# 32×32 block-tiled matmuls for the 16-to-32 merge of the GDN triangular inverse, with a smaller mask applied after the first product

A Trainium2 kernel in Tile, reviewed for correctness before it was run.

## The reference

~~~python
import math
import jax
import jax.numpy as jnp
from jax import lax
import numpy as np
D_MODEL = 1024
BATCH = 1
SEQ = 1024
DEPTH = 1
N_META = 16
CHUNK = 64
EPS = 1e-6
HG_HEADS = 4
HG_DIM = 128
HG_WIDTH = HG_HEADS * HG_DIM
GD_HEADS = 4
GD_DK = 128
GD_DV = 128
CONV_W = 4
N_GROUPS = 4
EXPERTS_PER_GROUP = 8
N_EXPERTS = N_GROUPS * EXPERTS_PER_GROUP
TOP_K_FINE = 2
D_FF_EXPERT = 512
MOE_BLOCK = 128
PROJ_SIZES = (HG_WIDTH, HG_WIDTH, HG_WIDTH, HG_WIDTH,
              GD_HEADS * GD_DK, GD_HEADS * GD_DK, GD_HEADS * GD_DV, GD_HEADS * GD_DV,
              GD_HEADS, GD_HEADS, D_MODEL, D_MODEL)
D_PROJ = sum(PROJ_SIZES)
kernel_name = 'hybrid_hgrn2_gdn_hmoe_block'
def rmsnorm(x, g):
    xf = x.astype(jnp.float32)
    y = xf * lax.rsqrt(jnp.mean(xf * xf, axis=-1, keepdims=True) + EPS) * g.astype(jnp.float32)
    return y.astype(x.dtype)
def head_rmsnorm(o, g):
    return o * lax.rsqrt(jnp.mean(o * o, axis=-1, keepdims=True) + EPS) * g.astype(jnp.float32)
def l2norm(t):
    return t * lax.rsqrt(jnp.sum(t * t, axis=-1, keepdims=True) + EPS)
def causal_depthwise_conv(x, w):
    return lax.conv_general_dilated(
        x, w[:, None, :].astype(x.dtype), window_strides=(1,), padding=[(CONV_W - 1, 0)],
        dimension_numbers=('NWC', 'WIO', 'NWC'), feature_group_count=x.shape[-1])
def run_chunked(step, state0, seqs):
    bsz, length = seqs[0].shape[:2]
    n_chunks = (length - N_META) // CHUNK
    state, out_meta = step(state0, tuple(s[:, :N_META] for s in seqs))
    real = tuple(jnp.moveaxis(s[:, N_META:].reshape(bsz, n_chunks, CHUNK, *s.shape[2:]), 1, 0) for s in seqs)
    _, out_real = lax.scan(step, state, real)
    out_real = jnp.moveaxis(out_real, 0, 1).reshape(bsz, n_chunks * CHUNK, *out_real.shape[3:])
    return jnp.concatenate([out_meta, out_real], axis=1)
def hgrn2_chunk(S, inp):
    q, k, v, logf = inp
    C = q.shape[1]
    b = jnp.cumsum(logf, axis=1)
    incl = jnp.tril(jnp.ones((C, C), dtype=bool))
    decay = jnp.exp(jnp.where(incl[None, :, :, None, None], b[:, :, None] - b[:, None, :], -jnp.inf))
    attn = jnp.einsum('bthk,bshk,btshk->bhts', q, k, decay)
    o = jnp.einsum('bthk,bhkv->bthv', q * jnp.exp(b), S) + jnp.einsum('bhts,bshv->bthv', attn, v)
    b_end = b[:, -1:]
    S_new = jnp.exp(b_end[:, 0])[..., None] * S + jnp.einsum('bshk,bshv->bhkv', k * jnp.exp(b_end - b), v)
    return S_new, o
def gdn_chunk(S, inp):
    q, k, v, beta, g = inp
    C = q.shape[1]
    q, k, v = (t.transpose(0, 2, 1, 3) for t in (q, k, v))
    beta = beta.transpose(0, 2, 1)
    G = jnp.cumsum(g, axis=1).transpose(0, 2, 1)
    incl = jnp.tril(jnp.ones((C, C), dtype=bool))
    strict = jnp.tril(jnp.ones((C, C), dtype=bool), -1)
    ratio = jnp.exp(jnp.where(incl, G[..., :, None] - G[..., None, :], -jnp.inf))
    L = jnp.where(strict, beta[..., :, None] * ratio * jnp.einsum('bhtk,bhsk->bhts', k, k), 0.0)
    rhs = jnp.concatenate([beta[..., None] * v, (beta * jnp.exp(G))[..., None] * k], axis=-1)
    sol = lax.linalg.triangular_solve(jnp.eye(C, dtype=L.dtype) + L, rhs,
                                      left_side=True, lower=True, unit_diagonal=True)
    u0, w = sol[..., :GD_DV], sol[..., GD_DV:]
    u = u0 - jnp.einsum('bhtk,bhkv->bhtv', w, S)
    attn = jnp.einsum('bhtk,bhsk->bhts', q, k) * ratio
    o = jnp.exp(G)[..., None] * jnp.einsum('bhtk,bhkv->bhtv', q, S) + jnp.einsum('bhts,bhsv->bhtv', attn, u)
    G_end = G[..., -1:]
    S_new = jnp.exp(G_end)[..., None] * S + jnp.einsum('bhsk,bhsv->bhkv', k * jnp.exp(G_end - G)[..., None], u)
    return S_new, o.transpose(0, 2, 1, 3)
def token_mixer(h, lb, w_in, conv_w, A_log, dt_bias, hg_norm_g, gd_norm_g, hg_up, gd_up, w_out):
    f32 = jnp.float32
    bsz, length, _ = h.shape
    idx = []
    acc = 0
    for s in PROJ_SIZES[:-1]:
        acc += s
        idx.append(acc)
    proj = h @ w_in.astype(h.dtype)
    hq, hf, hi, hg, gq, gk, gv, gz, gbeta, ga, pre_ga, pre_gb = jnp.split(proj, idx, axis=-1)
    def heads(t, n_h, d):
        return t.reshape(bsz, length, n_h, d)
    fgate = lb + (1.0 - lb) * jax.nn.sigmoid(hf.astype(f32))
    q_a = heads(jax.nn.silu(hq.astype(f32)), HG_HEADS, HG_DIM)
    k_a = heads(1.0 - fgate, HG_HEADS, HG_DIM)
    logf = heads(jnp.log(fgate), HG_HEADS, HG_DIM)
    v_a = heads(hi.astype(f32), HG_HEADS, HG_DIM)
    S0a = jnp.zeros((bsz, HG_HEADS, HG_DIM, HG_DIM), f32)
    o_a = run_chunked(hgrn2_chunk, S0a, (q_a, k_a, logf and v_a, logf) if False else (q_a, k_a, v_a, logf))
    o_a = head_rmsnorm(o_a, hg_norm_g) * jax.nn.silu(heads(hg.astype(f32), HG_HEADS, HG_DIM))
    o_a = o_a.reshape(bsz, length, HG_WIDTH).astype(h.dtype)
    qkv = jax.nn.silu(causal_depthwise_conv(jnp.concatenate([gq, gk, gv], axis=-1), conv_w)).astype(f32)
    cq, ck, cv = jnp.split(qkv, [GD_HEADS * GD_DK, 2 * GD_HEADS * GD_DK], axis=-1)
    q_b = l2norm(heads(cq, GD_HEADS, GD_DK)) * (GD_DK ** -0.5)
    k_b = l2norm(heads(ck, GD_HEADS, GD_DK))
    v_b = heads(cv, GD_HEADS, GD_DV)
    beta = jax.nn.sigmoid(gbeta.astype(f32))
    g = -jnp.exp(A_log.astype(f32)) * jax.nn.softplus(ga.astype(f32) + dt_bias.astype(f32))
    S0b = jnp.zeros((bsz, GD_HEADS, GD_DK, GD_DV), f32)
    o_b = run_chunked(gdn_chunk, S0b, (q_b, k_b, v_b, beta, g))
    o_b = head_rmsnorm(o_b, gd_norm_g) * jax.nn.silu(heads(gz.astype(f32), GD_HEADS, GD_DV))
    o_b = o_b.reshape(bsz, length, GD_HEADS * GD_DV).astype(h.dtype)
    merged = (jax.nn.sigmoid(pre_ga) * (o_a @ hg_up.astype(h.dtype))
              + jax.nn.sigmoid(pre_gb) * (o_b @ gd_up.astype(h.dtype)))
    return merged @ w_out.astype(h.dtype)
def hierarchical_moe(h, rg_w, rg_b, re_w, re_b, w_gate, w_up, w_down):
    bsz, length, d = h.shape
    T = bsz * length
    xf = h.reshape(T, d)
    g_logits = (xf @ rg_w.astype(h.dtype)).astype(jnp.float32) + rg_b.astype(jnp.float32)
    g_prob = jax.nn.softmax(g_logits, axis=-1)
    grp = jnp.argmax(g_logits, axis=-1)
    p_grp = jnp.take_along_axis(g_prob, grp[:, None], axis=-1)
    e_logits = ((xf @ re_w.astype(h.dtype)).astype(jnp.float32) + re_b.astype(jnp.float32))
    e_logits = e_logits.reshape(T, N_GROUPS, EXPERTS_PER_GROUP)
    sel = jnp.take_along_axis(e_logits, grp[:, None, None], axis=1)[:, 0]
    top_p, top_i = lax.top_k(jax.nn.softmax(sel, axis=-1), TOP_K_FINE)
    weights = p_grp * top_p / jnp.sum(top_p, axis=-1, keepdims=True)
    expert_ids = grp[:, None] * EXPERTS_PER_GROUP + top_i
    A = T * TOP_K_FINE
    e_flat = expert_ids.reshape(A).astype(jnp.int32)
    tok_flat = jnp.repeat(jnp.arange(T, dtype=jnp.int32), TOP_K_FINE)
    w_flat = weights.reshape(A)
    order = jnp.argsort(e_flat)
    e_s, tok_s, w_s = e_flat[order], tok_flat[order], w_flat[order]
    counts = jnp.bincount(e_flat, length=N_EXPERTS)
    start = jnp.cumsum(counts) - counts
    padded = ((counts + MOE_BLOCK - 1) // MOE_BLOCK) * MOE_BLOCK
    pend = jnp.cumsum(padded)
    pstart = pend - padded
    dest = pstart[e_s] + (jnp.arange(A, dtype=jnp.int32) - start[e_s])
    n_blocks = -(-A // MOE_BLOCK) + N_EXPERTS
    P = n_blocks * MOE_BLOCK
    row_tok = jnp.full((P,), T, dtype=jnp.int32).at[dest].set(tok_s)
    x_ext = jnp.concatenate([xf, jnp.zeros((1, d), xf.dtype)], axis=0)
    x_buf = x_ext[row_tok].reshape(n_blocks, MOE_BLOCK, d)
    blk_expert = jnp.clip(jnp.searchsorted(pend, jnp.arange(n_blocks) * MOE_BLOCK, side='right'), 0, N_EXPERTS - 1)
    def expert_block(args):
        xb, e = args
        a = xb @ w_gate[e].astype(xb.dtype)
        u = xb @ w_up[e].astype(xb.dtype)
        return (jax.nn.silu(a) * u) @ w_down[e].astype(xb.dtype)
    y_buf = lax.map(expert_block, (x_buf, blk_expert)).reshape(P, d)
    y_s = (y_buf[dest].astype(jnp.float32) * w_s[:, None]).astype(h.dtype)
    out = jnp.zeros((T, d), h.dtype).at[tok_s].add(y_s)
    return out.reshape(bsz, length, d)
def setup_inputs(seed: int = 0) -> dict:
    key = jax.random.key(seed)
    ks = jax.random.split(key, 24)
    f32 = jnp.float32
    nrm = lambda k, shape, scale: jax.random.normal(k, shape, f32) * scale
    dt = jnp.exp(jax.random.uniform(ks[7], (DEPTH, GD_HEADS), f32, math.log(1e-3), math.log(1e-1)))
    return {
        'x': nrm(ks[0], (BATCH, SEQ, D_MODEL), 1.0),
        'meta_tokens': nrm(ks[1], (N_META, D_MODEL), 1.0),
        'hg_lb_logits': nrm(ks[2], (DEPTH + 1, HG_WIDTH), 0.5),
        'norm_mix_g': 1.0 + nrm(ks[3], (DEPTH, D_MODEL), 0.01),
        'w_in': nrm(ks[4], (DEPTH, D_MODEL, D_PROJ), D_MODEL ** -0.5),
        'gd_conv_w': nrm(ks[5], (DEPTH, CONV_W, 2 * GD_HEADS * GD_DK + GD_HEADS * GD_DV), CONV_W ** -0.5),
        'gd_A_log': jnp.log(jax.random.uniform(ks[6], (DEPTH, GD_HEADS), f32, 1.0, 16.0)),
        'gd_dt_bias': dt + jnp.log(-jnp.expm1(-dt)),
        'hg_norm_g': 1.0 + nrm(ks[8], (DEPTH, HG_DIM), 0.01),
        'gd_norm_g': 1.0 + nrm(ks[9], (DEPTH, GD_DV), 0.01),
        'hg_up': nrm(ks[10], (DEPTH, HG_WIDTH, D_MODEL), HG_WIDTH ** -0.5),
        'gd_up': nrm(ks[11], (DEPTH, GD_HEADS * GD_DV, D_MODEL), (GD_HEADS * GD_DV) ** -0.5),
        'w_out': nrm(ks[12], (DEPTH, D_MODEL, D_MODEL), D_MODEL ** -0.5),
        'norm_ffn_g': 1.0 + nrm(ks[13], (DEPTH, D_MODEL), 0.01),
        'router_group_w': nrm(ks[14], (DEPTH, D_MODEL, N_GROUPS), D_MODEL ** -0.5),
        'router_group_b': nrm(ks[15], (DEPTH, N_GROUPS), 0.01),
        'router_expert_w': nrm(ks[16], (DEPTH, D_MODEL, N_EXPERTS), D_MODEL ** -0.5),
        'router_expert_b': nrm(ks[17], (DEPTH, N_EXPERTS), 0.01),
        'w_gate': nrm(ks[18], (DEPTH, N_EXPERTS, D_MODEL, D_FF_EXPERT), D_MODEL ** -0.5),
        'w_up': nrm(ks[19], (DEPTH, N_EXPERTS, D_MODEL, D_FF_EXPERT), D_MODEL ** -0.5),
        'w_down': nrm(ks[20], (DEPTH, N_EXPERTS, D_FF_EXPERT, D_MODEL), D_FF_EXPERT ** -0.5),
        'final_norm_g': 1.0 + nrm(ks[21], (D_MODEL,), 0.01),
    }
def reference(x, meta_tokens, hg_lb_logits, norm_mix_g, w_in, gd_conv_w, gd_A_log, gd_dt_bias,
              hg_norm_g, gd_norm_g, hg_up, gd_up, w_out, norm_ffn_g, router_group_w, router_group_b,
              router_expert_w, router_expert_b, w_gate, w_up, w_down, final_norm_g):
    bsz = x.shape[0]
    meta = jnp.broadcast_to(meta_tokens[None].astype(x.dtype), (bsz, N_META, x.shape[-1]))
    h = jnp.concatenate([meta, x], axis=1)
    lb_table = jnp.cumsum(jax.nn.softmax(hg_lb_logits.astype(jnp.float32), axis=0), axis=0)
    for l in range(DEPTH):
        h = h + token_mixer(rmsnorm(h, norm_mix_g[l]), lb_table[l], w_in[l], gd_conv_w[l], gd_A_log[l],
                            gd_dt_bias[l], hg_norm_g[l], gd_norm_g[l], hg_up[l], gd_up[l], w_out[l])
        h = h + hierarchical_moe(rmsnorm(h, norm_ffn_g[l]), router_group_w[l], router_group_b[l],
                                 router_expert_w[l], router_expert_b[l], w_gate[l], w_up[l], w_down[l])
    h = rmsnorm(h, final_norm_g)
    return h[:, N_META:]
_drawn_inputs = setup_inputs
def setup_inputs(seed=0):
    import zlib
    import numpy as np
    out = dict(_drawn_inputs(seed))
    spreads = {}
    factors = {'norm_mix_g': 13.736,
     'hg_norm_g': 37.228,
     'gd_norm_g': 31.992,
     'router_group_b': 64.0,
     'router_expert_b': 32.584,
     'final_norm_g': 30.106,
     'norm_ffn_g': 8.0,
     'router_group_w': 3.304,
     'router_expert_w': 3.322,
     'w_gate': 3.111,
     'w_up': 2.895,
     'w_down': 2.9}
    for name, (base, spread) in spreads.items():
        noise = np.random.default_rng([zlib.crc32(name.encode()), seed]).standard_normal(out[name].shape)
        drawn = base * np.exp(spread * noise) if base else spread * noise
        out[name] = jnp.asarray(drawn.astype(out[name].dtype))
    for name, factor in factors.items():
        out[name] = (out[name] * factor).astype(out[name].dtype)
    return out
~~~

## The kernel before

This version passed the check below.

Parts that the change does not touch are left out, as marked.

~~~python
import math
from contextlib import ExitStack
import concourse.bass as bass
import concourse.tile as tile
from concourse import mybir
from concourse.masks import make_identity
from concourse._compat import with_exitstack
F32 = mybir.dt.float32
F32R = mybir.dt.float32r
I32 = mybir.dt.int32
I8 = mybir.dt.int8
AF = mybir.ActivationFunctionType
ALU = mybir.AluOpType
AX = mybir.AxisListType
PSUM = bass.MemoryType.PSUM
DRAM = bass.MemoryType.DRAM
P = 128
SEQ = 1024
NM = 16
T = SEQ + NM
D = 1024
KD = D // P
NH = 4
NC = SEQ // P
EPS = 1e-6
E_CONST = math.e
@with_exitstack
def block_kernel(ctx, tc, x, meta_tokens, hg_lb_logits, norm_mix_g, w_in, gd_conv_w, gd_A_log, gd_dt_bias,
# ... lines 29 to 33 left out
    V = nc.vector
    x2 = x[0]
    w_in2 = w_in[0]
    const = ctx.enter_context(tc.tile_pool(name="const", bufs=1))
    rst = ExitStack()
    cb = rst.enter_context(tc.tile_pool(name="cb", bufs=1))
    psp = ctx.enter_context(tc.tile_pool(name="psp", bufs=3, space=PSUM))
    psr = ctx.enter_context(tc.tile_pool(name="psr", bufs=5, space=PSUM))
    dr = ctx.enter_context(tc.tile_pool(name="dr", bufs=1, space=DRAM))
    def pj(name="pj"):
        return psp.tile([P, 512], F32, name=name, tag="pj")
    def pr(name="pr"):
        return psr.tile([P, 512], F32, name=name, tag="pr")
    ident = const.tile([P, P], F32, name="ident")
    make_identity(nc, ident)
    def split(hi, lo, src, eng=V):
        act(out=hi, in_=src, func=AF.Copy)
        return eng.tensor_tensor(out=lo, in0=src, in1=hi.bitcast(F32), op=ALU.subtract)
    def rowbc(ap, n):
        return bass.AP(tensor=ap.tensor, offset=ap.offset, ap=[[0, P], [1, n]])
    econst = const.tile([P, 1], F32, name="econst")
    V.memset(econst, E_CONST)
    mhalf = const.tile([P, 1], F32, name="mhalf")
    V.memset(mhalf, -0.5)
    phalf = cb.tile([P, 1], F32, name="phalf")
    V.memset(phalf, 0.5)
    def pexp(o, i):
        nc.gpsimd.tensor_tensor(o, econst[:i.shape[0]].to_broadcast(list(i.shape)), i, op=ALU.pow)
    v_dr = dr.tile([T, 512], F32, name="v_dr")
    al_dr = dr.tile([NH, SEQ], F32, name="al_dr")
    eg_dr = dr.tile([NH, SEQ], F32, name="eg_dr")
    am_dr = dr.tile([NH, NM], F32, name="am_dr")
    mix = ctx.enter_context(tc.tile_pool(name="mix", bufs=1, side="right"))
    wp = ctx.enter_context(tc.tile_pool(name="wp", bufs=2, side="right"))
    xhs = [mix.tile([P, KD // 2, T], F32R, name=f"xh{g}", tag=f"xh{g}") for g in range(2)]
    xl = mix.tile([P, KD, T], F32R, name="xl", tag="xl")
    gab = cb.tile([P, 9, 8], F32, name="gab")
    V.memset(gab[:, 0], 0.0)
    with tc.tile_pool(name="vw", bufs=1, side="right") as vw:
        gmix = vw.tile([P, D], F32, name="gmix")
        vws = []
        def vload(j):
            wr = vw.tile([P, KD, 260], F32, name="vwr", tag="vwr", bufs=2)
# ... lines 77 to 79 left out
            wh = vw.tile([P, KD, 260], F32R, name=f"vwh{j}")
            wl = vw.tile([P, KD, 260], F32R, name=f"vwl{j}")
# ... lines 82 to 84 left out
        for c in chunks:
# ... lines 86 to 88 left out
            xt = vw.tile([P, D], F32, name="xt", tag="xt", bufs=3)
# ... lines 90 to 93 left out
            sq = vw.tile([P, D], F32, name="sq", tag="sq", bufs=2)
            ss = vw.tile([P, 1], F32, name="ss", tag="ss", bufs=4)
            act(out=sq[:n], in_=xt[:n], func=AF.Square, accum_out=ss[:n])
            V.tensor_scalar(ss[:n], ss[:n], 1.0 / D, EPS, op0=ALU.mult, op1=ALU.add)
            rs = vw.tile([P, 1], F32, name="rs", tag="rs", bufs=4)
            nc.gpsimd.tensor_tensor(rs[:n], ss[:n], mhalf[:n], op=ALU.pow)
            xn = vw.tile([P, D], F32, name="xn", tag="xn", bufs=2)
# ... lines 101 to 110 left out
        for c in chunks:
            n = NM if c == 0 else P
            t0 = 0 if c == 0 else NM + (c - 1) * P
            vt = vw.tile([P, 512], F32, name="vt", tag="vt", bufs=2)
            for j in range(2):
                wh, wl = vws[j]
                ps = pj("vps")
                for k in range(KD):
# ... lines 119 to 121 left out
                    nc.tensor.matmul(ps[:n, 0:260], b, wh[:, k], start=False, stop=(k == KD - 1))
                act(out=vt[:n, j * 256:(j + 1) * 256], in_=ps[:n, 0:256], func=AF.Copy)
                act(out=gab[:n, c, j * 4:(j + 1) * 4], in_=ps[:n, 256:260], func=AF.Copy)
            nc.sync.dma_start(out=v_dr[t0:t0 + n], in_=vt[:n])
        pi = vw.tile([P, 1], I32, name="pi")
        nc.gpsimd.iota(pi, pattern=[[0, 1]], base=0, channel_multiplier=1)
        ji = vw.tile([P, P], I32, name="ji")
        nc.gpsimd.iota(ji, pattern=[[1, P]], base=0, channel_multiplier=0)
        masks = {}
        for m in (1, 2, 4, 8, 16):
            sh = m.bit_length()
            a = vw.tile([P, P], I32, name=f"mka{m}", tag="mka")
            b = vw.tile([P, 1], I32, name=f"mkb{m}", tag="mkb")
            V.tensor_scalar(a, ji, sh, None, op0=ALU.logical_shift_right)
            V.tensor_scalar(b, pi, sh, None, op0=ALU.logical_shift_right)
            af = vw.tile([P, P], F32, name=f"mkaf{m}", tag="mkaf")
            bf = vw.tile([P, 1], F32, name=f"mkbf{m}", tag="mkbf")
            V.tensor_copy(af, a)
            V.tensor_copy(bf, b)
            V.tensor_scalar(af, af, bf, None, op0=ALU.is_equal)
            a2 = vw.tile([P, P], I32, name=f"mkc{m}", tag="mka")
            b2 = vw.tile([P, 1], I32, name=f"mkd{m}", tag="mkb")
            V.tensor_scalar(a2, ji, sh - 1, None, op0=ALU.logical_shift_right)
            V.tensor_scalar(b2, pi, sh - 1, None, op0=ALU.logical_shift_right)
            cf = vw.tile([P, P], F32, name=f"mkcf{m}", tag="mkcf")
            df = vw.tile([P, 1], F32, name=f"mkdf{m}", tag="mkdf")
            V.tensor_copy(cf, a2)
            V.tensor_copy(df, b2)
            V.tensor_scalar(cf, cf, df, None, op0=ALU.is_gt)
            if m == 16:
                mf = cb.tile([P, P], F32, name="mask16f")
                V.tensor_tensor(mf, af, cf, op=ALU.mult)
                masks["16f"] = mf
            mk = cb.tile([P, P // 2], I8, name=f"mask{m}")
            rh = lambda a: a.rearrange("p (b a m) -> p b a m", a=2, m=m)[:, :, 1, :]
            V.tensor_tensor(mk.rearrange("p (b m) -> p b m", m=m), rh(af), rh(cf), op=ALU.mult)
            masks[m] = mk
    stg = cb.tile([72, P], F32, name="stg")
    V.memset(stg, 0.0)
    nc.sync.dma_start(out=stg[0:48], in_=gd_conv_w[0].rearrange("w (j p) -> (w j) p", p=P))
    nc.sync.dma_start(out=stg[48:56], in_=hg_lb_logits.rearrange("r (j p) -> (r j) p", p=P))
    nc.sync.dma_start(out=stg[56:57], in_=hg_norm_g)
    nc.sync.dma_start(out=stg[57:58], in_=gd_norm_g)
    nc.sync.dma_start(out=stg[64:72], in_=norm_ffn_g.rearrange("r (j p) -> (r j) p", p=P))
    pst = pr("pst")
    nc.tensor.transpose(out=pst[:, 0:72], in_=stg, identity=ident[0:72, 0:72])
    cols = const.tile([P, 72], F32, name="cols")
    V.tensor_copy(cols, pst[:, 0:72])
    lmax = cb.tile([P, NH], F32, name="lmax")
    l0, l1 = cols[:, 48:52], cols[:, 52:56]
    V.tensor_tensor(lmax, l0, l1, op=ALU.max)
    le = cb.tile([P, 2, NH], F32, name="le")
    V.tensor_tensor(le, cols[:, 48:56].rearrange("p (r j) -> p r j", r=2),
                    lmax[:, None, :].to_broadcast([P, 2, NH]), op=ALU.subtract)
    lex = cb.tile([P, 2 * NH], F32, name="lex")
    pexp(lex, le.rearrange("p r j -> p (r j)"))
    lsum = cb.tile([P, NH], F32, name="lsum")
    V.tensor_tensor(lsum, lex[:, 0:4], lex[:, 4:8], op=ALU.add)
    V.reciprocal(lsum, lsum)
    lb = cb.tile([P, NH], F32, name="lb")
    V.tensor_tensor(lb, lex[:, 0:4], lsum, op=ALU.mult)
    lba = cb.tile([P, NH], F32, name="lba")
    V.tensor_scalar(lba, lb, -0.5, 0.5, op0=ALU.mult, op1=ALU.add)
    lbb = cb.tile([P, NH], F32, name="lbb")
    V.tensor_scalar(lbb, lb, 0.5, 0.5, op0=ALU.mult, op1=ALU.add)
    hgg, gdg = cols[:, 56:57], cols[:, 57:58]
    alog = cb.tile([P, NH], F32, name="alog")
    nc.sync.dma_start(out=alog, in_=rowbc(gd_A_log, NH))
    dtb = cb.tile([P, NH], F32, name="dtb")
    nc.sync.dma_start(out=dtb, in_=rowbc(gd_dt_bias, NH))
    negA = cb.tile([P, NH], F32, name="negA")
    pexp(negA, alog)
    V.tensor_scalar(negA, negA, -1.0, None, op0=ALU.mult)
    NE, NX, CB = 32, 20, 112
    PQ = 12
    ND = NE - 3
    NT = SEQ // CB
    NB = NE + NX
    BIG = 1.0e6
    def iota(name, n, base=0, step=1, cm=0):
        a = const.tile([P, n], I32, name=name + "i", tag="iotai")
        nc.gpsimd.iota(a, pattern=[[step, n]], base=base, channel_multiplier=cm)
        b = const.tile([P, n], F32, name=name)
# ... lines 205 to 214 left out
    tri = const.tile([P, P], F32R, name="tri")
    V.tensor_scalar(tri, io128, pid, None, op0=ALU.is_gt)
    ones = const.tile([P, P], F32R, name="ones")
    V.tensor_scalar(ones, io128, -1.0, None, op0=ALU.is_gt)
    oa_dr = dr.tile([NH, P, SEQ], F32, name="oa_dr")
    ob_dr = dr.tile([NH, P, SEQ], F32, name="ob_dr")
    CS = P * P + P
# ... lines 222 to 225 left out
    pj_dr = dr.tile([7, NH, P, T], F32, name="pj_dr")
    n_dr = dr.tile([2, NC * CS], F32, name="n_dr")
    t_dr = dr.tile([2, NC * CS], F32, name="t_dr")
    xx_dr = dr.tile([2, NC * CS], F32, name="xx_dr")
    h2_dr = dr.tile([SEQ + 1 + P, D], F32, name="h2_dr")
    rec = rst.enter_context(tc.tile_pool(name="rec", bufs=1, side="right"))
    BL = ((0, 348), (348, 346), (694, 346))
    BR = ((16, 512), (528, 512))
    w_in_v = w_in2.rearrange("(k p) n -> p k n", p=P)
    def proj(col, blocks, evac):
        wr = wp.tile([P, KD, P], F32, name="wr", tag="wr", bufs=2)
        nc.sync.dma_start(out=wr, in_=w_in_v[:, :, col:col + P])
        wh = wp.tile([P, KD, P], F32R, name="wh", tag="wh")
        wl = wp.tile([P, KD, P], F32R, name="wl", tag="wl")
# ... lines 240 to 249 left out
    W = [P, SEQ]
    def rt(name, shape=None, tag="w", bufs=8):
        return rec.tile(shape or W, F32, name=name, tag=tag, bufs=bufs)
    zt = rt("zt")
    V.memset(zt, 0.0)
    for j in range(2):
# ... lines 256 to 258 left out
    def rs_(name, shape, bufs=2):
        return rec.tile(shape, F32, name=name, tag=name, bufs=bufs)
    def c3(a):
        return a.rearrange("p (c t) -> p c t", t=P)
    def rstd(o, z):
        nc.gpsimd.tensor_tensor(o, z, mhalf[:z.shape[0]].to_broadcast(list(z.shape)), op=ALU.pow)
    def headout(ops, bias, gcol, gate, dst):
        rns = []
        for q in range(2):
            sq = rt("sqs", [P, 512], tag="hh", bufs=4)
            act(out=sq, in_=ops[q], func=AF.Square)
            ss = rs_("ss", [P, 4])
            V.tensor_reduce(out=ss, in_=c3(sq), op=ALU.add, axis=AX.X)
            if bias is None:
                V.tensor_scalar(ss, ss, 1.0 / P, EPS, op0=ALU.mult, op1=ALU.add)
# ... lines 274 to 279 left out
        for q in range(2):
            on = rt("on", [P, 512], tag="hh", bufs=4)
            with tc.issue_after(lo.ins):
                V.tensor_tensor(c3(on), c3(ops[q]), rns[q][:, :, None].to_broadcast([P, 4, P]), op=ALU.mult)
            pt = pr("pt")
            with tc.issue_after(last.ins):
                for c in range(4):
                    nc.tensor.transpose(out=pt[:, c * P:(c + 1) * P], in_=on[:, c * P:(c + 1) * P], identity=ident)
            s = slice(q * 512, (q + 1) * 512)
            og = rt("og", [P, 512], tag="hh", bufs=4)
            gt = rt("gt", [P, 512], tag="hh", bufs=4)
            nc.sync.dma_start(out=gt, in_=gate[:, NM + q * 512:NM + (q + 1) * 512])
            V.scalar_tensor_tensor(og, pt, gcol, gt, op0=ALU.mult, op1=ALU.mult)
            nc.sync.dma_start(out=dst[:, s], in_=og)
    def spill(dst, func, scale=1.0):
        def ev(ps, t0, n):
            st = wp.tile([P, 512], F32, name="st", tag="st", bufs=3)
            act(out=st[:, :n], in_=ps, func=func, scale=scale)
            nc.scalar.dma_start(out=dst[:, t0:t0 + n], in_=st[:, :n])
        return ev
    def gdn_proj(h):
        r = [lambda i=i: proj(2048 + i * 512 + h * P, BL, spill(pj_dr[4 + i, h], AF.Copy)) for i in (1, 0, 2)]
        return r + [lambda: proj(2048 + 3 * 512 + h * P, BR, spill(pj_dr[3, h], AF.Silu))]
    def hg_proj(h):
# ... lines 304 to 306 left out
    def gdn(h, lo):
        j = h % 2
        kq = rt("kq", [P, NC, 2, P], tag="kq", bufs=1)
        km = rs_("km", [P, NM])
        for i, nm in enumerate(("k", "q", "v")):
            ci = (1, 0, 2)[i]
            pre = rt("pre" + nm, [P, T + 4], tag="pre", bufs=2)
            V.memset(pre[:, 0:3], 0.0)
            nc.sync.dma_start(out=pre[:, 3:3 + T], in_=pj_dr[4 + ci, h])
            cw = lambda w: cols[:, w * 12 + ci * 4 + h:w * 12 + ci * 4 + h + 1]
            y = rt("cy" + nm, [P, T], tag="cy", bufs=2)
            with tc.issue_after(lo.ins):
                V.tensor_scalar(y, pre[:, 0:T], cw(0), None, op0=ALU.mult)
            for w in range(1, 4):
# ... lines 321 to 324 left out
            else:
                act(out=kq[:, :, 0 if nm == "k" else 1, :], in_=c3(y[:, NM:T]), func=AF.Silu)
                if nm == "k":
                    act(out=km, in_=y[:, 0:NM], func=AF.Silu)
        ab = rt("ab")
        nc.sync.dma_start(out=ab, in_=rowbc(al_dr[h:h + 1], SEQ))
        egb = rt("egb")
        nc.sync.dma_start(out=egb, in_=rowbc(eg_dr[h:h + 1], SEQ))
        abm = rs_("abm", [NM, NM])
        nc.sync.dma_start(out=abm, in_=bass.AP(tensor=am_dr.tensor, offset=am_dr[h:h + 1].offset,
                                               ap=[[0, NM], [1, NM]]))
        dt_ = rt("dt")
        for c in range(NC):
            cs = slice(c * P, (c + 1) * P)
# ... lines 339 to 342 left out
        V.memset(ssk, 1.0)
        khat = rt("khat")
        vh = rt("vh")
        pm = pr("pm")
        nc.tensor.transpose(out=pm[0:NM, 0:P], in_=km, identity=ident)
        nc.tensor.transpose(out=pm[0:NM, P:2 * P], in_=vs[:, 0:NM], identity=ident)
        nc.tensor.matmul(pm[0:NM, 2 * P:2 * P + NM], km, km, start=True, stop=True, skip_group_check=True)
        sqm = rs_("sqm", [NM, P], bufs=1)
        act(out=sqm, in_=pm[0:NM, 0:P], func=AF.Square)
        V.tensor_reduce(out=ssk[0:NM, 0:1], in_=sqm, op=ALU.add, axis=AX.X)
        pk = []
        for q in range(2):
            p_ = pr("pk")
            for c in range(4):
                nc.tensor.transpose(out=p_[:, c * P:(c + 1) * P], in_=kq[:, q * 4 + c, 0, :], identity=ident)
            sqk = rt("sqk", [P, 512], tag="hh", bufs=4)
            act(out=sqk, in_=p_, func=AF.Square)
            V.tensor_reduce(out=ssk[:, 1 + q * 4:5 + q * 4], in_=c3(sqk), op=ALU.add, axis=AX.X)
            V.tensor_tensor(c3(khat)[:, q * 4:q * 4 + 4], c3(p_),
                            c3(dt_)[:, q * 4:q * 4 + 4, P - 1:P].to_broadcast([P, 4, P]), op=ALU.mult)
        V.tensor_scalar(ssk, ssk, EPS, None, op0=ALU.add)
        gam = rs_("gam", [P, 9])
# ... lines 365 to 368 left out
        sk = rs_("sk", [P, 9])
        nc.gpsimd.tensor_tensor(sk, ssk, phalf.to_broadcast([P, 9]), op=ALU.pow)
        for q in range(2):
            p_ = pr("pv")
# ... lines 373 to 375 left out
            V.tensor_tensor(c3(vh)[:, q * 4:q * 4 + 4], c3(p_),
                            sk[:, 1 + q * 4:5 + q * 4, None].to_broadcast([P, 4, P]), op=ALU.mult)
        ssq = rs_("ssq", [P, NC])
        for q in range(2):
            p_ = pr("pq")
            for c in range(4):
                nc.tensor.transpose(out=p_[:, c * P:(c + 1) * P], in_=kq[:, q * 4 + c, 1, :], identity=ident)
            sqq = rt("sqq", [P, 512], tag="hh", bufs=4)
            act(out=sqq, in_=p_, func=AF.Square)
            V.tensor_reduce(out=ssq[:, q * 4:q * 4 + 4], in_=c3(sqq), op=ALU.add, axis=AX.X)
        V.tensor_scalar(ssq, ssq, EPS * P, EPS * EPS * P, op0=ALU.mult, op1=ALU.add)
        dg = rt("dg")
        V.tensor_tensor(c3(dg), c3(dt_), ngam[:, 1:9, None].to_broadcast([P, NC, P]), op=ALU.mult)
        nn, at = dg, dt_
        for q in range(4):
            p_ = pr("pkk")
            for c in range(2):
                cc = q * 2 + c
                nc.tensor.matmul(p_[:, c * 256:(c + 1) * 256], kq[:, cc, 0, :],
                                 kq[:, cc].rearrange("p a t -> p (a t)"), start=True, stop=True,
                                 skip_group_check=True)
            pv = p_.rearrange("p (c a t) -> p c a t", c=2, a=2)
            V.tensor_tensor(c3(nn)[:, q * 2:q * 2 + 2], pv[:, :, 0], c3(dg)[:, q * 2:q * 2 + 2], op=ALU.mult)
            V.tensor_tensor(c3(at)[:, q * 2:q * 2 + 2], pv[:, :, 1], c3(dt_)[:, q * 2:q * 2 + 2], op=ALU.mult)
        nm_ = rs_("nm", [NM, NM])
        V.scalar_tensor_tensor(nm_, pm[0:NM, 2 * P:2 * P + NM], ngam[0:NM, 0:1], dm, op0=ALU.mult, op1=ALU.mult)
        nc.sync.dma_start(out=by_row(n_dr[j]), in_=c3(nn))
        nb_ = rs_("nb", [65, 16, 16], bufs=1)
        nc.sync.dma_start(out=nb_[0:64], in_=by_block(n_dr[j]))
# ... lines 405 to 407 left out
        V.memset(bass.AP(tensor=xb.tensor, offset=xb.offset, ap=[list(xb.ap[0]), [17, 16]]), 1.0)
        for i in range(1, 16):
            tmp = rs_("tmpb", [65, 15, 15], bufs=1)
            V.tensor_tensor(tmp[:, 0:i, 0:i], xb[:, 0:i, 0:i],
                            nb_[:, None, 0:i, i].to_broadcast([65, i, i]), op=ALU.mult)
            V.tensor_reduce(out=xb[:, 0:i, i], in_=tmp[:, 0:i, 0:i], op=ALU.add, axis=AX.X)
        tb = rs_("tmpb", [64, 16, 16], bufs=1)
        V.tensor_copy(tb, xb[0:64].rearrange("p a b -> p b a"))
        for src, dst in ((xb, xx_dr[j]), (tb, t_dr[j])):
            nc.sync.dma_start(out=by_block(dst), in_=src[0:64])
        xm = rs_("xm", [NM, NM])
        nc.sync.dma_start(out=xm, in_=xb[64:65].rearrange("p s t -> p (s t)"))
        tt = rt("tt")
        xx = rt("xx")
        nc.sync.dma_start(out=c3(tt), in_=by_row(t_dr[j]))
        nc.sync.dma_start(out=c3(xx), in_=by_row(xx_dr[j]))
        lo, after = yield
        t2, x2_ = tt, xx
        for q in range(2):
            s = slice(q * 512, (q + 1) * 512)
            p16 = rt("p16", [P, 512], tag="hh", bufs=4)
            V.tensor_tensor(c3(p16), c3(nn)[:, q * 4:q * 4 + 4],
                            masks["16f"][:, None, :].to_broadcast([P, 4, P]), op=ALU.mult)
            py = pr("py")
            for c in range(4):
                cs = slice(c * P, (c + 1) * P)
                gs = slice((q * 4 + c) * P, (q * 4 + c + 1) * P)
                with tc.issue_after(after.ins):
                    nc.tensor.matmul(py[:, cs], p16[:, cs], tt[:, gs], start=True, stop=True, skip_group_check=True)
            ys = rt("ys", [P, 512], tag="hh", bufs=4)
            act(out=ys, in_=py, func=AF.Copy)
            pt = pr("ptt")
            px = pr("pxx")
            for c in range(4):
                cs = slice(c * P, (c + 1) * P)
                gs = slice((q * 4 + c) * P, (q * 4 + c + 1) * P)
                nc.tensor.matmul(pt[:, cs], xx[:, gs], ys[:, cs], start=True, stop=True, skip_group_check=True)
                nc.tensor.matmul(px[:, cs], ys[:, cs], xx[:, gs], start=True, stop=True, skip_group_check=True)
            V.tensor_tensor(t2[:, s], pt, tt[:, s], op=ALU.add)
            V.tensor_tensor(x2_[:, s], px, xx[:, s], op=ALU.add)
        for m in (32, 64):
            nj = 64 // m
            for q in range(2):
                py = pr("py")
                for c in range(4):
                    for jj in range(nj):
                        l, r = slice(2 * m * jj, 2 * m * jj + m), slice(2 * m * jj + m, 2 * m * (jj + 1))
                        nc.tensor.matmul(c3(py)[r, c, l], c3(nn)[l, q * 4 + c, r], c3(t2)[l, q * 4 + c, l],
                                         start=True, stop=True, skip_group_check=True)
                y3 = c3(rt("ys", [P, 512], tag="hh", bufs=4))
                for jj in range(nj):
                    l, r = slice(2 * m * jj, 2 * m * jj + m), slice(2 * m * jj + m, 2 * m * (jj + 1))
                    act(out=y3[r, :, l], in_=c3(py)[r, :, l], func=AF.Copy)
                px = pr("pxx")
                pt = pr("ptt") if m == 32 else None
                for c in range(4):
                    for jj in range(nj):
                        l, r = slice(2 * m * jj, 2 * m * jj + m), slice(2 * m * jj + m, 2 * m * (jj + 1))
                        xrr = c3(x2_)[r, q * 4 + c, r]
                        nc.tensor.matmul(c3(px)[l, c, r], y3[r, c, l], xrr, start=True, stop=True,
                                         skip_group_check=True)
                        if m == 32:
                            nc.tensor.matmul(c3(pt)[r, c, l], xrr, y3[r, c, l], start=True, stop=True,
                                             skip_group_check=True)
                for jj in range(nj):
                    l, r = slice(2 * m * jj, 2 * m * jj + m), slice(2 * m * jj + m, 2 * m * (jj + 1))
                    act(out=c3(x2_)[l, q * 4:q * 4 + 4, r], in_=c3(px)[l, :, r], func=AF.Copy)
                    if m == 32:
                        act(out=c3(t2)[r, q * 4:q * 4 + 4, l], in_=c3(pt)[r, :, l], func=AF.Copy)
        rm = rs_("rm", [NM, P], bufs=1)
        V.tensor_scalar(rm, pm[0:NM, P:2 * P], sk[0:NM, 0:1], None, op0=ALU.mult)
        khm = rs_("khm", [NM, P], bufs=1)
        V.tensor_scalar(khm, pm[0:NM, 0:P], dm[:, NM - 1:NM], None, op0=ALU.mult)
        pm2 = pr("pm2")
        nc.tensor.matmul(pm2[0:NM, 0:P], xm, rm, start=True, stop=True, skip_group_check=True)
        ym = rs_("ym", [NM, P], bufs=1)
        act(out=ym, in_=pm2[0:NM, 0:P], func=AF.Copy, scale=gam[0:NM, 0:1])
        nc.tensor.matmul(pm2[:, 256:384], khm, ym, start=True, stop=True, skip_group_check=True)
        S = rs_("gS", [P, P], bufs=3)
        act(out=S, in_=pm2[:, 256:384], func=AF.Copy)
        qe = rt("qe")
        V.tensor_tensor(c3(qe), kq[:, :, 1, :], c3(egb), op=ALU.mult)
        ops = []
        for c in range(NC):
# ... lines 492 to 496 left out
            pc = pr("pc")
            nc.tensor.matmul(pc[:, 0:P], kq[:, c, 0, :], S, start=True, stop=True, skip_group_check=True)
            rr = rs_("rr", [P, P])
            V.scalar_tensor_tensor(rr, pc[:, 0:P], neg_eg[:, h * 8 + c:h * 8 + c + 1], vh[:, cs],
                                   op0=ALU.mult, op1=ALU.add)
            nc.tensor.matmul(pc[:, 128:256], x2_[:, cs], rr, start=True, stop=True, skip_group_check=True)
            yy = rs_("yy", [P, P])
            act(out=yy, in_=pc[:, 128:256], func=AF.Copy, scale=gam[:, c + 1:c + 2])
            nc.tensor.matmul(po[:, os_], qe[:, cs], S, start=True, stop=False, skip_group_check=True)
            nc.tensor.matmul(po[:, os_], at[:, cs], yy, start=False, stop=True, skip_group_check=True)
            if c < NC - 1:
                nc.tensor.matmul(pc[:, 256:384], khat[:, cs], yy, start=True, stop=True, skip_group_check=True)
                Sn = rs_("gS", [P, P], bufs=3)
                V.scalar_tensor_tensor(Sn, S, egb[:, c * P + P - 1:c * P + P], pc[:, 256:384],
                                       op0=ALU.mult, op1=ALU.add)
                S = Sn
        yield from headout(ops, ssq, gdg, pj_dr[3, h], ob_dr[h])
    def hgrn(h, lo):
        q = rt("hq", tag="hq", bufs=1)
        nc.sync.dma_start(out=q, in_=pj_dr[0, h][:, NM:T])
        f = rt("hf", [P, T], tag="hf", bufs=1)
        nc.sync.dma_start(out=f, in_=pj_dr[1, h])
        V.tensor_scalar(f, f, lba[:, h:h + 1], lbb[:, h:h + 1], op0=ALU.mult, op1=ALU.add)
        k = rt("hk", [P, T], tag="hk", bufs=1)
        V.tensor_scalar(k, f, -1.0, 1.0, op0=ALU.mult, op1=ALU.add)
        vt = rt("hv", tag="v", bufs=3)
        vsrc = v_dr[NM:T, h * P:(h + 1) * P].rearrange("(c s) v -> s c v", s=P)
        nc.sync.dma_start(out=c3(vt), in_=vsrc)
# ... lines 525 to 531 left out
        while m < NM:
            kv = kmm.rearrange("p (b a m) -> p b a m", a=2, m=m)
            pv = prev.rearrange("p (b a) -> p b a", a=2)
            nb2 = NM // (2 * m)
            V.tensor_tensor(kv[:, :, 0, :], kv[:, :, 0, :], pv[:, :, 1:2].to_broadcast([P, nb2, m]), op=ALU.mult)
            if nb2 > 1:
                nt = ttm[:, off:off + nb2]
# ... lines 539 to 544 left out
        kmT = rs_("hkmT", [NM, P], bufs=1)
        act(out=kmT, in_=pm[0:NM, 0:P], func=AF.Copy)
        nc.tensor.matmul(pm[:, 256:384], kmT, vm, start=True, stop=True, skip_group_check=True)
        S = rs_("hS", [P, P], bufs=3)
        act(out=S, in_=pm[:, 256:384], func=AF.Copy)
        kr = k[:, NM:T]
        A = rt("hA", tag="v", bufs=3)
        tot = rt("htot", [P, 512], tag="htot", bufs=1)
        def full(fn):
            for g in range(2):
                ps = pr("hps")
                for c in range(4):
                    gs = slice((g * 4 + c) * P, (g * 4 + c + 1) * P)
                    nc.tensor.matmul(ps[:, c * P:(c + 1) * P], kr[:, gs], q[:, gs], start=True, stop=True,
                                     skip_group_check=True)
                fn(c3(ps), slice(g * 4, g * 4 + 4))
        full(lambda ps, s: V.tensor_tensor(c3(A)[:, s], ps, ident[:, None, :].to_broadcast([P, 4, P]), op=ALU.mult))
        V.tensor_tensor(q, q, f[:, NM:T], op=ALU.mult)
        prev = f[:, NM:T]
        off = 0
        m = 1
        while m < P:
            if m <= 16:
                rv = lambda a: a.rearrange("p (b a m) -> p b a m", a=2, m=m)[:, :, 1, :]
                ps = pr("hps")
                for c in range(NC):
                    gs = slice(c * P, (c + 1) * P)
                    nc.tensor.matmul(ps[:, c * 64:(c + 1) * 64], kr[:, gs], rv(q[:, gs]), start=True, stop=True,
                                     skip_group_check=True)
                V.copy_predicated(A.rearrange("p (c b a m) -> p c b a m", c=NC, a=2, m=m)[:, :, :, 1, :],
                                  masks[m].rearrange("p (b m) -> p b m", m=m)[:, None].to_broadcast([P, NC, 64 // m, m]),
                                  ps.rearrange("p (c b m) -> p c b m", c=NC, m=m))
            else:
                for g in range(2):
                    ps = pr("hps")
                    for jj in range(64 // m):
                        l, r = slice(2 * m * jj, 2 * m * jj + m), slice(2 * m * jj + m, 2 * m * (jj + 1))
                        for c in range(4):
                            nc.tensor.matmul(c3(ps)[l, c, r], c3(kr)[:, g * 4 + c, l], c3(q)[:, g * 4 + c, r],
                                             start=True, stop=True, skip_group_check=True)
                        act(out=c3(A)[l, g * 4:g * 4 + 4, r], in_=c3(ps)[l, :, r], func=AF.Copy)
            nb2 = SEQ // (2 * m)
            qv = q.rearrange("p (b a m) -> p b a m", a=2, m=m)
# ... lines 588 to 607 left out
        for g in range(2):
# ... lines 609 to 611 left out
            for c in range(4):
# ... lines 613 to 619 left out
                if cc < NC - 1:
                    Sn = rs_("hS", [P, P], bufs=3)
                    V.scalar_tensor_tensor(Sn, S, prev[:, cc:cc + 1], pu[:, cs], op0=ALU.mult, op1=ALU.add)
                    S = Sn
        yield from headout(ops, None, hgg, pj_dr[2, h], oa_dr[h])
    heads = dbg.get("heads") or [(k, h) for h in range(NH) for k in ("h", "g")]
    def small(name, shape):
        return cb.tile(shape, F32, name=name)
# ... lines 628 to 675 left out
    pg_dr = dr.tile([16, P, T], F32, name="pg_dr")
    AT_G, AT_H, SP = (5, 8), (3,), 3
# ... lines 678 to 680 left out
    LA = 2
# ... lines 682 to 719 left out
    hf_dr = dr.tile([SEQ + 1, D], F32, name="hf_dr")
    lg = const.tile([P, NC, 36], F32, name="lg")
    rp = ctx.enter_context(tc.tile_pool(name="rp", bufs=1))
    rawp = ctx.enter_context(tc.tile_pool(name="rawp", bufs=1))
# ... lines 724 to 726 left out
    def r_(name, shape, dt=F32):
        return rp.tile(shape, dt, name=name)
    def bc(a, shape):
        return a.to_broadcast(shape)
    GROUPS = ((0, 4), (4, 7), (7, 8))
    NA = 2 * NC
# ... lines 733 to 737 left out
    def first_max(name, vals, n, hot):
        HC = vals.shape[1]
# ... lines 740 to 747 left out
    ohb1 = rp.tile([P, NA, NE], F32R, name="ohb1", tag="ohb1")
    ohef = ohe.rearrange("p a c e -> p (a c) e")
    def spread(oh, dst, n, ps=None, groups=GROUPS):
        ps = pr("ptb") if ps is None else ps
        for g in groups:
# ... lines 753 to 757 left out
    def choose(c0, c1):
# ... lines 759 to 763 left out
        sel = rp.tile([P, HC, NE], F32, name="sel", tag="sel")
# ... lines 765 to 785 left out
    def place(c0, c1):
        HC, cs = c1 - c0, slice(c0, c1)
        if c0 == 0:
            ohts.extend(rp.tile([P, NC, P], F32R, name=f"oht{a}", tag=f"ohs{a}") for a in range(2))
# ... lines 790 to 801 left out
        t4 = rp.tile([P, 2, HC, NE], F32, name="t4", tag="t4")
# ... lines 803 to 807 left out
    H = SEQ // 2
    ges = []
    tl = ctx.enter_context(tc.tile_pool(name="tl", bufs=1, side="right"))
    gffn = tl.tile([P, D], F32, name="gffn", tag="gffn")
# ... lines 812 to 814 left out
    wrt = tl.tile([P, KD, 36], F32, name="wrt")
# ... lines 816 to 818 left out
    brt = tl.tile([P, 36], F32, name="brt")
    nc.sync.dma_start(out=brt[:, 0:4], in_=rowbc(router_group_b, 4))
    nc.sync.dma_start(out=brt[:, 4:36], in_=rowbc(router_expert_b, 32))
    def bo(name, shape):
        return tl.tile(shape, F32R, name=name, tag="bo", bufs=2)
    def w3(load):
        wr = wp.tile([P, 8, P], F32, name="uw", tag="wr", bufs=2)
        load(wr)
        wh = wp.tile([P, 8, P], F32R, name="uwh", tag="wh")
        wl = wp.tile([P, 8, P], F32R, name="uwl", tag="wl")
# ... lines 829 to 836 left out
    def begin(h2):
        hT = wp.tile([P, KD, P], F32, name="hT", tag="wl")
        transposed(h2, hT, 0, 4)
        transposed(h2, hT, 4, 6)
        hf = wp.tile([P, D], F32, name="hff", tag="wh")
        ss = tl.tile([P, 2], F32, name="ss2", tag="ss2", bufs=2)
# ... lines 843 to 845 left out
    def finish(cc, h2, hT, hf, ss):
# ... lines 847 to 852 left out
        rs = tl.tile([P, 1], F32, name="rs2", tag="rs2", bufs=2)
# ... lines 854 to 868 left out
    for hv in range(2):
        hs = slice(hv * H, (hv + 1) * H)
        if hv == 0:
            old = [rp.tile([P, 2, H], F32, name=f"old{a}", tag=f"ohs{a}") for a in range(2)]
        oh = rawp.tile([P, 8, H], F32R, name="oh", tag="oh")
        tgs = rawp.tile([P, 4, H], F32, name="tgs", tag="tg")
        ol = bo("ol", [P, 8, H])
        for k in range(8):
            t_ = wp.tile([P, H], F32, name="old", tag="st", bufs=3) if hv else old[k % 2][:, k // 2 % 2]
            nc.sync.dma_start(out=t_, in_=(oa_dr if k < 4 else ob_dr)[k % 4][:, hs])
            split(oh[:, k], ol[:, k], t_)
        mm = [mix.tile([P, 8, H], F32R, name=f"mm{g}", tag=f"xh{g}") for g in range(2)]
# ... lines 881 to 903 left out
        for c in range(4):
            h2 = tl.tile([P, D], F32, name="h2", tag="h2", bufs=4)
            nc.sync.dma_start(out=h2, in_=x2[hv * H + c * P:hv * H + (c + 1) * P])
            h2s.append(h2)
        for q in range(4):
            wo = bo("wo", [P, 2, 8, 256])
            for g in range(2):
                wr = wp.tile([P, 8, P], F32, name="wor", tag="wr", bufs=2)
# ... lines 912 to 957 left out
    ptx = r_("ptx", [P, 1])
    def pick(after):
        with tc.issue_after(after.ins):
            cnt = off[:, NC:NC + 1, 0:ND]
# ... lines 962 to 976 left out
    def r_next(shape):
        return rp.tile(shape, F32, name="ptm", tag="ptm")
    wtp = r_("wtp", [P, 2, NA], F32R)
    def weigh(after):
        with tc.issue_after(after.ins):
# ... lines 982 to 990 left out
            ohw = rp.tile([P, NA, 2, NE], F32R, name="ohw", tag="ohb1")
# ... lines 992 to 999 left out
    def overflow():
# ... lines 1001 to 1018 left out
        for a in range(2):
            t8 = rp.tile([P, NC, NE], F32, name="t8", tag="t4")
# ... lines 1021 to 1036 left out
        ohc = rp.tile([P, NA, 3 * NX], F32R, name="ohc", tag="ohb1")
# ... lines 1038 to 1045 left out
        gt3 = rp.tile([1, NX, NE], F32, name="gt3", tag="ohb1")
# ... lines 1047 to 1058 left out
    mo = ctx.enter_context(tc.tile_pool(name="mo", bufs=1))
    XB, RMIN, DROP = 2, 4, 16
    XG = 6
    LA = 1
    nraw, nuse, early = [0], [0], []
    h4 = [tl.tile([P, D], F32, name=f"h4{i}", tag="h2", bufs=4) for i in range(4)]
# ... lines 1065 to 1068 left out
    for pool, tag, n, b in ((mix, "xl", 4, 1), (rawp, "tg", 1, 1), (rawp, "oh", 2, 1), (wp, "wr", 0, 2), (tl, "bo", 2, 2),
                            (mix, "xh0", 2, 1)):
        if n == 0:
            raws.append([pool.tile([P, 1024], F32, name=f"rawh{i}", tag=tag, bufs=b) for i in range(2)])
        else:
            t_ = pool.tile([P, n, 2048], F32, name="raw" + tag, tag=tag, bufs=b)
            raws += [[t_[:, i, 0:1024], t_[:, i, 1024:], t_[:, i]] for i in range(n)]
    sx = mix.tile([P, 4, 1024], F32R, name="sx", tag="xh1")
    whs = [sx[:, i] for i in range(2)] + [wp.tile([P, 1024], F32R, name=f"mwh{i}", tag="wh") for i in range(2)]
    wls = [sx[:, i + 2] for i in range(2)] + [wp.tile([P, 1024], F32R, name=f"mwl{i}", tag="wl") for i in range(2)]
    wls.append(tl.tile([P, 1024], F32R, name="mwl4", tag="gffn"))
    xTs = tl.tile([P, 2, 2, KD, CB], F32R, name="xTs", tag="bo", bufs=2)
    sg, hh0 = (wp.tile([P, 512], F32, name="msg" + str(i), tag="st", bufs=3) for i in range(2))
    hT = mo.tile([P, 2, 4, CB], F32R, name="hT")
# ... lines 1083 to 1124 left out
    def stage_gu(xTs, load):
        pgu = []
        for j, src in enumerate((wg_e, wu_e)):
            pss = [pr("pgu") if i and j else psp.tile([P, 512], F32, name="pgu", tag="pj") for i in range(len(xTs))]
# ... lines 1129 to 1140 left out
        for i, (pg, pu) in enumerate(zip(*pgu)):
            act(out=sg[:CB], in_=pg[:CB], func=AF.Silu)
            hh = rp.tile([P, 512], F32, name="mhh1", tag="ohb1") if i else hh0
# ... lines 1144 to 1146 left out
    def stage_h(hhs):
        r = []
        for i, hh in enumerate(hhs):
# ... lines 1150 to 1153 left out
            if i:
                hx = rp.tile([P, 2, 4, CB], F32R, name="hx", tag="ohs1")
# ... lines 1156 to 1196 left out
    def ahead(m):
        while len(got) < len(gq) and gq[len(got)][0] <= m:
            i, e = len(got), gq[len(got)][1]
            if i == XG:
                xgs.append(rp.tile([P, D], F32, name="xg2", tag="ohs0"))
# ... lines 1202 to 1234 left out
    FS = 768
# ... lines 1236 to 1240 left out
    rowf = mo.tile([P, 1], F32, name="rowf")
    V.tensor_copy(rowf, lridx)
    rowc = mo.tile([P, NC], F32, name="rowc")
# ... lines 1244 to 1246 left out
    def normout(c):
        acc = accs[c]
        ss = mo.tile([P, 1], F32, name="fss", tag="fss", bufs=4)
        act(out=acc[1], in_=acc[0], func=AF.Square, accum_out=ss)
        V.tensor_scalar(ss, ss, 1.0 / D, EPS, op0=ALU.mult, op1=ALU.add)
        rs = mo.tile([P, 1], F32, name="frs", tag="frs", bufs=4)
# ... lines 1253 to 1276 left out
    nxo = mo.tile([1, 1], I32, name="nxo")
# ... lines 1278 to 1282 left out
    with tc.For_i(0, oreg, 1) as j:
        nreg = nc.values_load(nxi[0:1, 0:1], min_val=0, max_val=NX - 1)
        with tc.For_i(0, nreg, 1) as i:
            gi = mo.tile([P, 2], I32, name="ovi")
            V.tensor_copy(gi[:, 0:1], tabi[:, bass.ds(i + NE + 1, 1)])
            V.tensor_copy(gi[:, 1:2], rowi[:, bass.ds(i + NE + 1, 1)])
            wc = mo.tile([P, 1], F32, name="ovw")
# ... lines 1290 to 1298 left out
_INS = ['x', 'meta_tokens', 'hg_lb_logits', 'norm_mix_g', 'w_in', 'gd_conv_w', 'gd_A_log', 'gd_dt_bias',
        'hg_norm_g', 'gd_norm_g', 'hg_up', 'gd_up', 'w_out', 'norm_ffn_g', 'router_group_w', 'router_group_b',
        'router_expert_w', 'router_expert_b', 'w_gate', 'w_up', 'w_down', 'final_norm_g']
_OUTS = [((1, 1024, 1024), 'float32')]
def kernel(**inputs):
# ... lines 1304 to 1308 left out
    for name in _INS:
        a = _np.ascontiguousarray(inputs[name])
        arrays[f"in_{name}_dram"] = a
        args.append(nc.dram_tensor(f"in_{name}_dram", a.shape, mybir.dt.from_np(a.dtype), kind="ExternalInput").ap())
    for i, (shape, dtype) in enumerate(_OUTS):
        dt = mybir.dt.from_np(_np.dtype(dtype))
        args.append(nc.dram_tensor(f"out_{i}_dram", shape, dt, kind="ExternalOutput").ap())
# ... lines 1316 to 1321 left out
~~~

## The change

In the gated-delta heads, the inverse of each 128×128 chunk is grown from 16×16 diagonal blocks. The first merge, to 32×32, used full 128-wide matmuls on a masked copy of `nn`. The change runs that merge as 32×32 matmuls on the four diagonal blocks of every chunk, so all eight chunks fit in 256 columns of one PSUM bank. The mask becomes a [128, 32] pattern applied while the first product is evacuated, and only the 32×32 diagonal blocks of `t2` and `x2_` are updated in place.

~~~diff
--- before.py
+++ after.py
@@ -146,13 +146,16 @@
             cf = vw.tile([P, P], F32, name=f"mkcf{m}", tag="mkcf")
             df = vw.tile([P, 1], F32, name=f"mkdf{m}", tag="mkdf")
             V.tensor_copy(cf, a2)
             V.tensor_copy(df, b2)
+            if m == 16:
+                lf = vw.tile([P, P], F32, name="mklf")
+                V.tensor_scalar(lf, cf, df, None, op0=ALU.is_lt)
+                V.tensor_tensor(lf, af, lf, op=ALU.mult)
+                mf = cb.tile([P, 32], F32, name="mask16f")
+                V.tensor_reduce(out=mf, in_=lf.rearrange("p (b t) -> p t b", b=4), op=ALU.add, axis=AX.X)
+                masks["16f"] = mf
             V.tensor_scalar(cf, cf, df, None, op0=ALU.is_gt)
-            if m == 16:
-                mf = cb.tile([P, P], F32, name="mask16f")
-                V.tensor_tensor(mf, af, cf, op=ALU.mult)
-                masks["16f"] = mf
             mk = cb.tile([P, P // 2], I8, name=f"mask{m}")
             rh = lambda a: a.rearrange("p (b a m) -> p b a m", a=2, m=m)[:, :, 1, :]
             V.tensor_tensor(mk.rearrange("p (b m) -> p b m", m=m), rh(af), rh(cf), op=ALU.mult)
             masks[m] = mk
@@ -422,30 +425,33 @@
         nc.sync.dma_start(out=c3(tt), in_=by_row(t_dr[j]))
         nc.sync.dma_start(out=c3(xx), in_=by_row(xx_dr[j]))
         lo, after = yield
         t2, x2_ = tt, xx
-        for q in range(2):
-            s = slice(q * 512, (q + 1) * 512)
-            p16 = rt("p16", [P, 512], tag="hh", bufs=4)
-            V.tensor_tensor(c3(p16), c3(nn)[:, q * 4:q * 4 + 4],
-                            masks["16f"][:, None, :].to_broadcast([P, 4, P]), op=ALU.mult)
-            py = pr("py")
-            for c in range(4):
-                cs = slice(c * P, (c + 1) * P)
-                gs = slice((q * 4 + c) * P, (q * 4 + c + 1) * P)
-                with tc.issue_after(after.ins):
-                    nc.tensor.matmul(py[:, cs], p16[:, cs], tt[:, gs], start=True, stop=True, skip_group_check=True)
-            ys = rt("ys", [P, 512], tag="hh", bufs=4)
-            act(out=ys, in_=py, func=AF.Copy)
-            pt = pr("ptt")
-            px = pr("pxx")
-            for c in range(4):
-                cs = slice(c * P, (c + 1) * P)
-                gs = slice((q * 4 + c) * P, (q * 4 + c + 1) * P)
-                nc.tensor.matmul(pt[:, cs], xx[:, gs], ys[:, cs], start=True, stop=True, skip_group_check=True)
-                nc.tensor.matmul(px[:, cs], ys[:, cs], xx[:, gs], start=True, stop=True, skip_group_check=True)
-            V.tensor_tensor(t2[:, s], pt, tt[:, s], op=ALU.add)
-            V.tensor_tensor(x2_[:, s], px, xx[:, s], op=ALU.add)
+        py = pr("py")
+        with tc.issue_after(after.ins):
+            for c in range(NC):
+                for b in range(4):
+                    bs = slice(b * 32, b * 32 + 32)
+                    nc.tensor.matmul(py[bs, c * 32:c * 32 + 32], c3(nn)[bs, c, bs], c3(tt)[bs, c, bs], start=True, stop=True,
+                                     skip_group_check=True)
+        ys = rt("ys", [P, 512], tag="hh", bufs=4)[:, 0:256]
+        V.tensor_tensor(ys.rearrange("p (c t) -> p c t", c=NC), py[:, 0:256].rearrange("p (c t) -> p c t", c=NC),
+                        masks["16f"][:, None, :].to_broadcast([P, NC, 32]), op=ALU.mult)
+        pt = pr("ptt")
+        for c in range(NC):
+            for b in range(4):
+                bs, cs = slice(b * 32, b * 32 + 32), slice(c * 32, c * 32 + 32)
+                nc.tensor.matmul(pt[bs, cs], c3(xx)[bs, c, bs], ys[bs, cs], start=True, stop=True, skip_group_check=True)
+        px = pr("pxx")
+        for c in range(NC):
+            for b in range(4):
+                bs, cs = slice(b * 32, b * 32 + 32), slice(c * 32, c * 32 + 32)
+                nc.tensor.matmul(px[bs, cs], ys[bs, cs], c3(xx)[bs, c, bs], start=True, stop=True, skip_group_check=True)
+        for b in range(4):
+            bs = slice(b * 32, b * 32 + 32)
+            for dst, ps in ((t2, pt), (x2_, px)):
+                d = c3(dst)[bs, :, bs]
+                V.tensor_tensor(d, ps[bs, 0:256].rearrange("p (c t) -> p c t", c=NC), d, op=ALU.add)
         for m in (32, 64):
             nj = 64 // m
             for q in range(2):
                 py = pr("py")
~~~

## The check

The check is the build for the chip, then a run in the instruction-level simulator with its race detector on. The run must end, and the outputs must be finite and agree with the reference within bounds. The ways it can end:

A. it passes
B. a data race: two accesses to the same memory (SBUF, PSUM or DRAM) that nothing orders, a PSUM bank conflict among them
C. a semaphore race: a wait that different increments can meet, or an increment or clear that is not ordered with a wait and can change what the wait sees
D. deadlock or hang: instructions wait on each other for ever, whether the build finds the cycle, the simulator stops, or the run times out
E. NaN or inf turns up in an output or on the way
F. wrong values: finite, but they differ from the reference by more than the check allows
G. a read of memory that was never written or still holds another tile's data, or an access out of bounds
H. the build refuses the kernel: no space, an operand or instruction that the hardware rules do not allow, or a check of the builder such as low-precision accumulation
I. the chip stops the program with an error

## The review, before the run

**Mask and algebra (highest risk).** The old code masked `nn` to s in the first 16 and t in the second 16 of a 32-block. The new code multiplies unmasked `nn` and masks the product.
- For t in the second half and v in the first, `py[t,v] = sum_s nn[s,t]*tt[s,v]`. `tt` holds only 16×16 diagonal blocks, so rows s ≥ 16 contribute exact zeros, including any diagonal entries of `nn`. The surviving terms match the old ones.
- Everything else must be removed, so the mask needs p in the second half and column below 16.
- At m=16, `sh` is 5. `af` is `j>>5 == p>>5`, and `lf` is `j>>4 < p>>4`, the reverse of the old `is_gt`. That is correct because rows are now t.
- `lf.rearrange("p (b t) -> p t b", b=4)` reduced over X sums the four blocks, only one of which is nonzero. The result is 0 or 1 in [P, 32].
- `cf` is read before the in-place `is_gt` overwrites it, so the integer masks are unchanged.
- Zeros outside the 16-blocks of `tt` and `xx` were already required by the old full-width products. `at` uses `dt_` without a further mask, so `nn` is finite and zero below the diagonal.

**Second products.** `pt = xx.T @ ys` and `px = ys.T @ xx` per block keep the old operand order. The old products were zero outside the 32-blocks, so skipping those updates loses nothing. Later stages read the untouched zeros from the DMA.

**PE tile positions.** Each matmul has K=M=N=32, with operands and output at partition 32b. The passing m=32 stage already uses the same kind of tile: `pt[r,c,l]` from `xrr` at `r` gives (32,32) and (96,96). Its `py` and `px` also place different row tiles in different quadrants of one bank. In the new code only row tile b writes quadrant b. That avoids the TensorE write conflict which the Trainium skill's PSUM page describes for two row tiles on one bank and quadrant.

**PSUM contents.** Eight chunks times 32 columns is 256, inside one bank. Every matmul is a complete group, so clearing written-bits with `start=True` cannot harm a later accumulation. All 128 partitions of columns 0:256 are written before `py[:, 0:256]` or `ps[bs, 0:256]` is read.

**PSUM slots.** Tag `pr` has five. `py` is released after `ys`, then `pt` and `px` are live together with the held `pm`. The old loop also needed two tiles beyond the held ones, and needed them twice. Tag `hh` loses `p16` and one `ys`. The `issue_after(after.ins)` edge still points to an instruction traced earlier, so no cycle appears.

**Ordering.** The in-place adds on `c3(dst)[bs, :, bs]` have RAW on `pt`/`px` and WAR on PE reads of `tt` and `xx`. Tile records all of these and serializes same-bank pairs of two engines within a tile. The later ACT writes to `x2_[l, …, r]` now follow the DMA directly instead of a full DVE rewrite. That is an ordinary tracked WAW.

**DVE rules.** Each changed `tensor_tensor` has one PSUM and one SBUF input. The different-quadrant hang, which needs two SBUF inputs, does not apply. Partition starts 0/32/64/96 with 32 rows are fine, and the in-place pattern is identical for `out` and `in1`.

**Space.** `mklf` adds 512 B per partition to `vw`, giving about 89 KB from the visible tiles. `rec`, which later sits on the same stack base, needs about 104 KB. `mask16f` shrinks from 512 B to 128 B.

**Names.** `s` and `gs` vanish from this section, and `cs` is rebound. The visible later stages use none of the removed names. The final chunk loop must set its own `cs` per chunk, as it had to before.

**Numerics.** The same nonzero fp32 products are summed. Only rounding order could differ, with a remote chance of flipping a routing tie.

The place deserving least trust is the post-product mask, because it depends on both its orientation and the zeros in `tt`. Both check out.

Chances: A 0.92, B 0.015, C 0.005, D 0.01, E 0.005, F 0.025, G 0.005, H 0.01, I 0.005.

Forecast: A

## The result

The version passed the check. It also gave the right result on a Trainium2 chip.

## Which parts matter

Each of these was run through the same check:

- the change without its part at lines 150 to 154 (from `V.tensor_scalar(cf, cf, df, None, op0=ALU.is_gt)`) of the kernel before: was refused by the build ("AssertionError: Failed to broadcast [[128, 128], [1, 1], [1, 128]] to [128, 8, 32] /   line 1320, in kernel: block_kernel(tc, *args) /   line 711, in block_kernel: recs[i].send(done[-1])")
- the change without its part at lines 426 to 447 (from `for q in range(2):`) of the kernel before: was refused by the build ("AssertionError: Failed to broadcast [[32, 128], [1, 1], [1, 32]] to [128, 4, 128] /   line 1320, in kernel: block_kernel(tc, *args) /   line 711, in block_kernel: recs[i].send(done[-1])")

## Why

**Mask orientation.** The first product now uses unmasked `nn`, so the mask has to act on `py`, whose rows are t and whose columns are v. At m = 16, `sh` is 5. `af` is then equality of `j >> 5` and `p >> 5`, and `V.tensor_scalar(lf, cf, df, None, op0=ALU.is_lt)` keeps `j >> 4 < p >> 4`. What survives is p in the second half and the column in the first half of the same 32-block.

The reduction over `lf.rearrange("p (b t) -> p t b", b=4)` adds four blocks of which only one can be nonzero, so `mask16f` holds 0 or 1 in 32 columns. The new lines read `cf` before `is_gt` overwrites it, so `mask16` in its int8 form is unchanged.

Keeping the old `is_gt` would have been a small slip with a large effect. It would select t in the first half and v in the second, where the product needs `nn[s,t]` with s in the second half. If `nn` is zero below its diagonal, as the causal use of `dt_` suggests, `ys` would be all zero and the merge would add nothing. That variant was not run.

**Zeros the product relies on.** With v in the first half, rows s in the second half drop out because `tt` is zero there. The kernel before already needed that zero: it added `pt` onto `tt` at the same place with `V.tensor_tensor(t2[:, s], pt, tt[:, s], op=ALU.add)`. The lines that fill those zeros are partly left out, so they are inferred from the earlier pass.

**PSUM.** Eight chunks of 32 columns make 256 fp32, inside one bank. Every matmul has `start=True, stop=True`, so no partial sum stays open for a later clear of written-bits to spoil. A second accumulating matmul per block, issued after other blocks of that quadrant had started, would lose that protection.

Block b reads partitions 32b and writes partitions 32b, so each quadrant receives only one row tile. The Trainium skill's page "PSUM — Partial Sum Buffer" says that different row tiles writing one bank and quadrant at the same time collide. Stacking the outputs of all four blocks on partitions 0 to 31 of one bank could have met that case (not run).

The loops over `c` and `b` write all 128 partitions of columns 0 to 255. The readers take `py[:, 0:256]`, `ps[bs, 0:256]` and the sliced `ys`. Reading all 512 columns, as the old code did, would have reached unwritten PSUM.

**Ordering.** The evacuation of `py` into `ys`, the products that read `ys`, and the adds through `d = c3(dst)[bs, :, bs]` form a chain of tile dependencies. The adds are written after every matmul of this merge that reads `tt` or `xx`; the later stages read the updated tiles. `d` is both input and output with one access pattern, so the in-place add has no shifted overlap.

**Runs with a part left out.** Both were refused by the build. With the old 128-wide mask, the new code failed with "Failed to broadcast [[128, 128], [1, 1], [1, 128]] to [128, 8, 32]". With the old loop, the new mask failed to broadcast to `[128, 4, 128]`. They show that the two parts must change together in shape. They say nothing about values, since neither reached the simulator.

**Not settled.** No run tests the orientation, the zeros in `tt`, or the slot counts one at a time. The margin of the numerical check and any gain in speed are not shown. That the parts are right is derived from the code and agrees with the pass in the simulator and on the chip.

## On a chip

The check counts a PSUM bank conflict as a data race, but a simulator pass alone does not show what silicon does if TensorE row tiles or the engines that read PSUM meet in one bank and quadrant, which the Trainium skill's PSUM page describes as an error or wrong data. Here the version also gave the right result on a Trainium2 chip, so no wrong data from such a meeting showed there. How the simulator treats concurrent row tiles is not shown.

## The review in hindsight

The forecast was right. The deciding step was working the product out by index, "For t in the second half and v in the first, `py[t,v] = sum_s nn[s,t]*tt[s,v]`", and then checking that `is_lt` is the mask that fits rows of t. The second decisive step was matching row tile b to quadrant b and comparing it with the m = 32 stage that already passed.

One sentence is inaccurate: "Each changed `tensor_tensor` has one PSUM and one SBUF input." The new `V.tensor_tensor(lf, af, lf, op=ALU.mult)` has two SBUF inputs. Both are full 128-partition tiles starting at partition 0, so the hang over different quadrants still cannot start from it and the conclusion stands.

The statement that `nn` is zero below the diagonal was inferred from the use of `at`, because the lines that build `dt_` are left out. For this mask, finite values of `nn` are enough, since the zeros of `tt` remove the unwanted terms.

## What to carry to other kernels

When a mask moves from a matmul operand to its product, write the product out by index, derive the mask again for the product's rows and columns (here it came out transposed), and name the zeros in the other operand that now do the rest of the masking. When a wide matmul is cut into 32×32 blocks, check that each quadrant of a PSUM bank gets one row tile, that each group is complete in itself, and that readers take only the columns written. A left-out part that fails on a shape shows that two edits belong together, not that either has the right values.
